# Shorter tail of the last expert pair: earlier keeps, activations and row gating, and a narrow scatter reordered by column half

A Trainium2 kernel in raw Bass, reviewed for correctness before it was run.

## The reference

~~~python
import jax, jax.numpy as jnp
from jax import lax
import numpy as np
D_MODEL = 1024
BATCH = 1
SEQ = 256
DEPTH = 2
CHUNK = 64
Q_BLOCK = 128
EPS = 1e-6
N_MOD = 6
MLA_HEADS = 8
MLA_NOPE = 64
MLA_ROPE = 32
MLA_V = 64
Q_LORA = 256
KV_LORA = 128
ROPE_BASE = 10000.0
SB_HEADS = 8
SB_HEAD_DIM = 64
MLA_WIDTH = MLA_HEADS * MLA_V
SB_WIDTH = SB_HEADS * SB_HEAD_DIM
MIX_WIDTH = MLA_WIDTH + SB_WIDTH
IN_COLS = Q_LORA + KV_LORA + MLA_ROPE + 3 * SB_WIDTH
SPLIT_POINTS = (Q_LORA, Q_LORA + KV_LORA, Q_LORA + KV_LORA + MLA_ROPE,
                Q_LORA + KV_LORA + MLA_ROPE + SB_WIDTH,
                Q_LORA + KV_LORA + MLA_ROPE + 2 * SB_WIDTH)
D_FF = 2560
N_EXPERTS = 8
TOP_K = 2
D_FF_EXPERT = 3584
N_DENSE = (DEPTH + 1) // 2
N_MOE = DEPTH // 2
kernel_name = 'hymba_mla_stickbreaking_moe_adaln_chunk_causal'
def rms_norm(x, g):
    xf = x.astype(jnp.float32)
    y = xf * lax.rsqrt(jnp.mean(xf * xf, axis=-1, keepdims=True) + EPS)
    return (y * g.astype(jnp.float32)).astype(x.dtype)
def apply_rotary(x, cos, sin):
    half = x.shape[-1] // 2
    x1, x2 = x[..., :half], x[..., half:]
    cos = cos.astype(x.dtype)
    sin = sin.astype(x.dtype)
    return jnp.concatenate([x1 * cos - x2 * sin, x2 * cos + x1 * sin], axis=-1)
def swiglu(x, w_gate, w_up, w_down):
    return (jax.nn.silu(x @ w_gate) * (x @ w_up)) @ w_down
def sweep_query_blocks(q, block_fn):
    b, h, s, dq = q.shape
    nb = s // Q_BLOCK
    qb = jnp.moveaxis(q.reshape(b, h, nb, Q_BLOCK, dq), 2, 0)
    out = lax.map(lambda args: block_fn(args[0], args[1]), (qb, jnp.arange(nb)))
    return jnp.moveaxis(out, 0, 2).reshape(b, h, s, out.shape[-1])
def mla_attention(q, k, v):
    scale = (MLA_NOPE + MLA_ROPE) ** -0.5
    key_chunk = jnp.arange(k.shape[2]) // CHUNK
    def block(qblk, i):
        q_chunk = (i * Q_BLOCK + jnp.arange(Q_BLOCK)) // CHUNK
        allowed = key_chunk[None, :] <= q_chunk[:, None]
        logits = jnp.einsum('bhqd,bhkd->bhqk', qblk, k,
                            preferred_element_type=jnp.float32) * scale
        logits = jnp.where(allowed, logits, -jnp.inf)
        p = jax.nn.softmax(logits, axis=-1)
        return jnp.einsum('bhqk,bhkd->bhqd', p.astype(v.dtype), v)
    return sweep_query_blocks(q, block)
def stick_breaking_attention(q, k, v):
    scale = SB_HEAD_DIM ** -0.5
    key_idx = jnp.arange(k.shape[2])
    def block(qblk, i):
        q_idx = i * Q_BLOCK + jnp.arange(Q_BLOCK)
        strict = key_idx[None, :] < q_idx[:, None]
        z = jnp.einsum('bhqd,bhkd->bhqk', qblk, k,
                       preferred_element_type=jnp.float32) * scale
        log_keep = jnp.where(strict, jax.nn.log_sigmoid(-z), 0.0)
        key_axis = log_keep.ndim - 1
        log_stick = lax.cumsum(log_keep, axis=key_axis, reverse=True) - log_keep
        a = jnp.where(strict, jnp.exp(jax.nn.log_sigmoid(z) + log_stick), 0.0)
        return jnp.einsum('bhqk,bhkd->bhqd', a.astype(v.dtype), v)
    return sweep_query_blocks(q, block)
def token_mixer(h, cos, sin, w_in, g_q_lat, w_uq, g_kv_lat, w_ukv, g_grp_mla, g_grp_sb, w_out):
    b, s, _ = h.shape
    proj = h @ w_in
    c_q, c_kv, k_rope, q_sb, k_sb, v_sb = jnp.split(proj, SPLIT_POINTS, axis=-1)
    q = (rms_norm(c_q, g_q_lat) @ w_uq).reshape(b, s, MLA_HEADS, MLA_NOPE + MLA_ROPE)
    q_nope = q[..., :MLA_NOPE]
    q_rope = apply_rotary(q[..., MLA_NOPE:], cos[:, :, None, :], sin[:, :, None, :])
    kv = (rms_norm(c_kv, g_kv_lat) @ w_ukv).reshape(b, s, MLA_HEADS, MLA_NOPE + MLA_V)
    k_nope, v_mla = kv[..., :MLA_NOPE], kv[..., MLA_NOPE:]
    k_rope = apply_rotary(k_rope, cos, sin)
    q_mla = jnp.concatenate([q_nope, q_rope], axis=-1)
    k_mla = jnp.concatenate(
        [k_nope, jnp.broadcast_to(k_rope[:, :, None, :], (b, s, MLA_HEADS, MLA_ROPE))], axis=-1)
    o_mla = mla_attention(q_mla.transpose(0, 2, 1, 3), k_mla.transpose(0, 2, 1, 3),
                          v_mla.transpose(0, 2, 1, 3))
    o_mla = o_mla.transpose(0, 2, 1, 3).reshape(b, s, MLA_WIDTH)
    def heads(t):
        return t.reshape(b, s, SB_HEADS, SB_HEAD_DIM).transpose(0, 2, 1, 3)
    o_sb = stick_breaking_attention(heads(q_sb), heads(k_sb), heads(v_sb))
    o_sb = o_sb.transpose(0, 2, 1, 3).reshape(b, s, SB_WIDTH)
    merged = jnp.concatenate([rms_norm(o_mla, g_grp_mla), rms_norm(o_sb, g_grp_sb)], axis=-1)
    return merged @ w_out
def moe_swiglu(h, w_router, b_router, w_gate, w_up, w_down):
    b, s, d = h.shape
    t = h.reshape(b * s, d)
    logits = (t @ w_router + b_router).astype(jnp.float32)
    top_vals, top_idx = lax.top_k(logits, TOP_K)
    top_w = jax.nn.softmax(top_vals, axis=-1)
    combine = jnp.sum(jax.nn.one_hot(top_idx, N_EXPERTS, dtype=jnp.float32) * top_w[..., None],
                      axis=1).astype(t.dtype)
    out = jnp.zeros_like(t)
    for e in range(N_EXPERTS):
        out = out + combine[:, e:e + 1] * swiglu(t, w_gate[e], w_up[e], w_down[e])
    return out.reshape(b, s, d)
def setup_inputs(seed: int = 0) -> dict:
    key = jax.random.key(seed)
    ks = jax.random.split(key, 24)
    f32 = jnp.float32
    def nrm(k, shape, scale):
        return jax.random.normal(k, shape, f32) * scale
    def gain(k, shape):
        return 1.0 + 0.1 * jax.random.normal(k, shape, f32)
    offset = jax.random.randint(ks[2], (BATCH, 1), 0, 64) * CHUNK
    positions = (offset + jnp.arange(SEQ, dtype=jnp.int32)[None, :]).astype(jnp.int32)
    return {
        'x': nrm(ks[0], (BATCH, SEQ, D_MODEL), 1.0),
        'c': nrm(ks[1], (BATCH, D_MODEL), 1.0),
        'positions': positions,
        'w_ada': nrm(ks[3], (DEPTH, D_MODEL, N_MOD * D_MODEL), 0.5 * D_MODEL ** -0.5),
        'b_ada': nrm(ks[4], (DEPTH, N_MOD * D_MODEL), 0.02),
        'g_mix': gain(ks[5], (DEPTH, D_MODEL)),
        'g_ffn': gain(ks[6], (DEPTH, D_MODEL)),
        'w_in': nrm(ks[7], (DEPTH, D_MODEL, IN_COLS), D_MODEL ** -0.5),
        'g_q_lat': gain(ks[8], (DEPTH, Q_LORA)),
        'w_uq': nrm(ks[9], (DEPTH, Q_LORA, MLA_HEADS * (MLA_NOPE + MLA_ROPE)), Q_LORA ** -0.5),
        'g_kv_lat': gain(ks[10], (DEPTH, KV_LORA)),
        'w_ukv': nrm(ks[11], (DEPTH, KV_LORA, MLA_HEADS * (MLA_NOPE + MLA_V)), KV_LORA ** -0.5),
        'g_grp_mla': gain(ks[12], (DEPTH, MLA_WIDTH)),
        'g_grp_sb': gain(ks[13], (DEPTH, SB_WIDTH)),
        'w_out': nrm(ks[14], (DEPTH, MIX_WIDTH, D_MODEL), MIX_WIDTH ** -0.5),
        'w_ff_gate': nrm(ks[15], (N_DENSE, D_MODEL, D_FF), D_MODEL ** -0.5),
        'w_ff_up': nrm(ks[16], (N_DENSE, D_MODEL, D_FF), D_MODEL ** -0.5),
        'w_ff_down': nrm(ks[17], (N_DENSE, D_FF, D_MODEL), D_FF ** -0.5),
        'w_router': nrm(ks[18], (N_MOE, D_MODEL, N_EXPERTS), D_MODEL ** -0.5),
        'b_router': nrm(ks[19], (N_MOE, N_EXPERTS), 0.01),
        'w_ex_gate': nrm(ks[20], (N_MOE, N_EXPERTS, D_MODEL, D_FF_EXPERT), D_MODEL ** -0.5),
        'w_ex_up': nrm(ks[21], (N_MOE, N_EXPERTS, D_MODEL, D_FF_EXPERT), D_MODEL ** -0.5),
        'w_ex_down': nrm(ks[22], (N_MOE, N_EXPERTS, D_FF_EXPERT, D_MODEL), D_FF_EXPERT ** -0.5),
        'g_final': gain(ks[23], (D_MODEL,)),
    }
def reference(x, c, positions, w_ada, b_ada, g_mix, g_ffn, w_in, g_q_lat, w_uq, g_kv_lat,
              w_ukv, g_grp_mla, g_grp_sb, w_out, w_ff_gate, w_ff_up, w_ff_down, w_router,
              b_router, w_ex_gate, w_ex_up, w_ex_down, g_final):
    half = MLA_ROPE // 2
    inv_freq = ROPE_BASE ** (-jnp.arange(half, dtype=jnp.float32) / half)
    ang = positions.astype(jnp.float32)[..., None] * inv_freq
    cos, sin = jnp.cos(ang), jnp.sin(ang)
    c_act = jax.nn.silu(c)
    for layer in range(DEPTH):
        mod = c_act @ w_ada[layer] + b_ada[layer]
        shift_m, scale_m, gate_m, shift_f, scale_f, gate_f = [
            m[:, None, :] for m in jnp.split(mod, N_MOD, axis=-1)]
        h = rms_norm(x, g_mix[layer]) * (1.0 + scale_m) + shift_m
        mixed = token_mixer(h, cos, sin, w_in[layer], g_q_lat[layer], w_uq[layer],
                            g_kv_lat[layer], w_ukv[layer], g_grp_mla[layer], g_grp_sb[layer],
                            w_out[layer])
        x = x + gate_m * mixed
        h = rms_norm(x, g_ffn[layer]) * (1.0 + scale_f) + shift_f
        if layer % 2 == 0:
            i = layer // 2
            y = swiglu(h, w_ff_gate[i], w_ff_up[i], w_ff_down[i])
        else:
            i = layer // 2
            y = moe_swiglu(h, w_router[i], b_router[i], w_ex_gate[i], w_ex_up[i], w_ex_down[i])
        x = x + gate_f * y
    return rms_norm(x, g_final)
_drawn_inputs = setup_inputs
def setup_inputs(seed=0):
    import zlib
    import numpy as np
    out = dict(_drawn_inputs(seed))
    spreads = {}
    factors = {'g_q_lat': 3.918, 'b_router': 7.861}
    for name, (base, spread) in spreads.items():
        noise = np.random.default_rng([zlib.crc32(name.encode()), seed]).standard_normal(out[name].shape)
        drawn = base * np.exp(spread * noise) if base else spread * noise
        out[name] = __import__('jax').numpy.asarray(drawn.astype(out[name].dtype))
    for name, factor in factors.items():
        out[name] = (out[name] * factor).astype(out[name].dtype)
    return out
~~~

## The kernel before

This version passed the check below.

Parts that the change does not touch are left out, as marked.

~~~python
import math
from contextlib import ExitStack
from itertools import islice
import numpy as np
import concourse.bass as bass
from concourse import mybir
ALU = mybir.AluOpType
ACT = mybir.ActivationFunctionType
AX = mybir.AxisListType
F32 = mybir.dt.float32
F32R = mybir.dt.float32r
I32 = mybir.dt.int32
U32 = mybir.dt.uint32
P = 128
EPS = 1e-6
CHUNK = 64
MASKED = -1e30
ROPE_BASE = 10000.0
EXP_LN = "natural_log_exp_and_others"
ABSENT = 4096.0
RAW = 7
HALF = 64
SPLIT = 3
PAIR_SPLIT = 5
UNIT = 2048
TURN = (6.28125, float(np.float32(0.0019350051879882812)), float(2 * np.pi - 6.28125 - 0.0019350051879882812))
ROUND = 12582912.0
PI_IN = 3.1415925
def trunk_kernel(nc, x_in, c_in, positions, w_ada, b_ada, g_mix, g_ffn, w_in, g_q_lat, w_uq, g_kv_lat,
                 w_ukv, g_grp_mla, g_grp_sb, w_out, w_ff_gate, w_ff_up, w_ff_down, w_router, b_router,
                 w_ex_gate, w_ex_up, w_ex_down, g_final, out):
    L, D, _ = w_ada.shape
    T = x_in.shape[1]
    G = T // P
    KD = D // P
    QL, KVL = g_q_lat.shape[1], g_kv_lat.shape[1]
    MW, SW = g_grp_mla.shape[1], g_grp_sb.shape[1]
    HD = 64
    H = SW // HD
    QW = w_uq.shape[2] // H
    RO = QW - HD
    RH = RO // 2
    LAT = QL + KVL + RO
    FF = w_ff_gate.shape[2]
    E, FE = w_ex_gate.shape[1], w_ex_gate.shape[3]
    FC, EC = FF // 512, FE // 512
# ... lines 47 to 49 left out
    POOL_SUMS = [(0, 6), (0, 7), (0, 8), (1, 10), (1, 11)]
# ... lines 51 to 80 left out
    IN_FF = range(10, 20)
    ada_units = [(l, c, half) for l, c in chunks for half in range(2)]
    FF_FIRST = 3
# ... lines 84 to 160 left out
    NU = len(order)
# ... lines 162 to 165 left out
    PAIRS = E // 2
    COLS = 6
    LAST = EC - 1
    TOGETHER = [tuple(range(c, min(c + 2, EC))) for c in range(0, EC, 2)]
    FINAL = len(TOGETHER) - 1
# ... lines 171 to 184 left out
    ROW_ORDER = (0, 2, 1, 3)
# ... lines 186 to 190 left out
    FIRST_BODY, BODY = len(body[0]), len(body[1])
# ... lines 192 to 196 left out
    with ExitStack() as ctx:
        def sb(name, shape, dt=F32, where=None):
            return (where or ctx).enter_context(nc.sbuf_tensor(name, shape, dt))
        def sem(name):
            return ctx.enter_context(nc.semaphore(name))
        bank = [ctx.enter_context(nc.psum_tensor(f"bank{i}", [P, 512], F32)) for i in range(8)]
# ... lines 203 to 381 left out
        ONE_LAYER = 3
# ... lines 383 to 391 left out
        def _(sp):
# ... lines 393 to 412 left out
            for n in range(2, N0):
                if n == 17:
                    for part, t in ((2, gate_m), (5, gate_f)):
                        sp.dma_start(t[:, :], bias(0, part)).then_inc(bias_in, 16)
                if n == n_ff + 8:
                    sp.wait_ge(x_done, 4)
                    sp.dma_start(gate_m[:, :], bias(1, 2)).then_inc(bias_in, 16)
                if n == n_second + RAW + 1:
                    sp.wait_ge(x_done, 8)
                    sp.dma_start(gate_f[:, :], bias(1, 5)).then_inc(bias_in, 16)
                load(n)
            def load_expert_unit(n, kind, c, half, e):
# ... lines 425 to 454 left out
            for n, (_, who, kind, s, i) in enumerate(body[0]):
                if n < RAW:
                    wait_freed(N0 + n - RAW)
                else:
                    sp.wait_ge(lo_done, S0 + n - RAW + 1)
                if who == "S" and not narrow:
                    narrow.append(expert_at(1, 1))
                load_pair_unit(N0 + n, kind, s, i, 0 if who == "L" else narrow[0])
            with sp.Fori(1, PAIRS) as p:
                wide, narrow, old = expert_at(p * 2, 1), expert_at(p * 2 + 1, 1), expert_at(p * 2 - 1, 1)
                for j, (q, who, kind, s, i) in enumerate(body[1]):
                    sp.wait_ge(lo_done, p * BODY + (S0 + FIRST_BODY - BODY + j - RAW + 1))
                    load_pair_unit(N0 + FIRST_BODY + j, kind, s, i, old if q == 0 else wide if who == "L" else narrow)
            narrow = expert_at(2 * PAIRS - 1, 1)
            for u in last_downs:
                sp.wait_ge(lo_done, S0 + number[u] - RAW + 1)
                load_pair_unit(N0 + number[u], "down", FINAL, u[4], narrow)
            sp.wait_ge(up_added, PAIRS * EC)
            sp.dma_start(final_gain[:, :], g_final.rearrange("(o d) -> o d", o=1).to_broadcast([P, D])).then_inc(final_in, 16)
            sp.wait_ge(place_done, 1)
            more = sp.value_load(full_i[0:1, 0:1])
            with sp.If(more > P):
                with sp.Fori(0, E) as q:
                    e = expert_at(q, 0)
                    for j, (kind, c, half) in enumerate(order):
                        sp.wait_ge(lo_done, q * NU + (S0 + E * NU + j - RAW + 1))
                        load_expert_unit(N0 + j, kind, c, half, e)
            for g in range(G):
# ... lines 483 to 554 left out
        def _(act_e):
# ... lines 556 to 786 left out
            def used(u):
                act_e.wait_ge(split_used, S0 + number[u] + 1)
            def wide_rows(n):
                used((n, "L", "down", FINAL, 1))
                for i in range(2):
                    act_e.activation(ye_hi[:, i * 512:(i + 1) * 512], bank[4 + i][:, :], ACT.Copy,
                                     scale=w_slot[:, 0:1]).then_inc(yel_done, 1)
            def narrow_rows(n):
                used((n, "S", "down", FINAL, 1))
                for i in range(2):
                    act_e.activation(ys_hi[:, i * 512:(i + 1) * 512], bank[6 + i][:, :], ACT.Copy,
                                     scale=w_slot[:, 1:2]).then_inc(yes_done, 1)
            def evacuate_l(n, half):
                act_e.wait_ge(hgl_ready, n * 2 + (half + 1))
# ... lines 801 to 807 left out
            def keep_selection(i, n, ready, dst, done):
                act_e.wait_ge(ready, n + 1)
                act_e.activation(dst[:, :], bank[6 + i][:, 0:T], ACT.Copy).then_inc(done, 1)
                act_e.activation(w_slot[:, i:i + 1], bank[6 + i][:, T:T + 1], ACT.Copy).then_inc(done, 1)
            def high_s(p, s):
                m = len(TOGETHER[s])
                act_e.wait_ge(f_tp, p * len(TOGETHER) + s + 1)
                act_e.activation(f_pack[:, 0:4 * m, 0:HALF], bank[2][:, 0:4 * m * HALF].rearrange("p (k t) -> p k t", t=HALF),
                                 ACT.Copy).then_inc(fhi_done, 1)
            def pair(p):
                def silu_l(s, a):
                    used((p, "L", "gate", s, 2 * len(TOGETHER[s]) - 1))
                    act_e.wait_ge(f_tp, p * len(TOGETHER) + s)
                    act_e.activation(in_blocks(e_act[:, a, :]), by_row_pairs(bank[a][:, :]), ACT.Silu).then_inc(esilu, 1)
                def high_l(s, a):
                    act_e.wait_ge(e_tp, p * EC + (TOGETHER[s][a] + 1))
# ... lines 824 to 826 left out
                def keep_gate(s, a):
                    used((p, "S", "gate", s, 2 * len(TOGETHER[s]) - 1))
                    act_e.activation(g_low[:, a, :], bank[a][:, :], ACT.Copy).then_inc(gate_kept, 1)
                def keep_up(q, s, a):
                    used((q, "S", "up", s, 2 * len(TOGETHER[s]) - 1))
                    act_e.activation(u_low[:, a, :], bank[2 + a][:, :], ACT.Copy).then_inc(up_kept, 1)
                def silu_s(q, s, a):
                    act_e.wait_ge(gate_added, q * EC + (TOGETHER[s][a] + 1))
                    act_e.activation(in_blocks(e_act[:, a, :]), by_row_pairs(bank[a][:, :]), ACT.Silu).then_inc(fsilu, 1)
                for u in body[p]:
                    q, who, kind, s, i = u
                    if number[u] >= 4:
                        pair_hi_of(number[u])
                    mine, m = q == p, len(TOGETHER[s])
                    key = (who, kind)
                    if u == (0, "L", "up", 0, 3):
                        silu_l(0, 0)
                        silu_l(0, 1)
                    if u == (p - 1, "S", "down", FINAL, i) and kind == "down":
                        silu_l(0, i)
                    if mine and key == ("S", "down") and s + 1 < FINAL and i < 2:
                        silu_l(s + 1, i)
                    if u == (p, "S", "down", FINAL - 1, 1):
                        silu_l(FINAL, 0)
                    if mine and s < FINAL and (key, i) == ((("S", "gate"), 3) if s > 0 else (("S", "up"), 0 if p > 0 else 3)):
                        high_l(s, 0)
                        high_l(s, 1)
                    if u == (p, "S", "up", FINAL, 1):
                        high_l(FINAL, 0)
                    if mine and key == ("S", "up") and i == 3:
                        keep_gate(s, 0)
                        keep_gate(s, 1)
                    if u == (p, "L", "down", FINAL, 1):
                        keep_gate(FINAL, 0)
                    if mine and key == ("L", "down") and i == 3:
                        keep_up(p, s, 0)
                        keep_up(p, s, 1)
                    if u == (p, "L", "gate", 0, 1) and p > 0:
                        keep_up(p - 1, FINAL, 0)
                        silu_s(p - 1, FINAL, 0)
                    if mine and key == ("L", "gate") and i == 1 and s > 0:
                        silu_s(p, s - 1, 0)
                        silu_s(p, s - 1, 1)
                    if u == (p, "L", "up", 0, 0) and p > 0:
                        wide_rows(p - 1)
                    if u == (p, "L", "up", 0, 1) and p > 0:
                        high_s(p - 1, FINAL)
                    if mine and key == ("L", "up") and i == 0 and 0 < s < FINAL:
                        high_s(p, s - 1)
                    if u == (p, "S", "down", FINAL - 1, 0):
                        high_s(p, FINAL - 1)
                    if u == (p, "S", "gate", 0, 3) and p > 0:
                        narrow_rows(p - 1)
                    if u == (p, "L", "gate", 1, 3):
                        keep_selection(0, p, tl_ready, sel_t, tl_done)
                        keep_selection(1, p, ts_ready, sel_ts, ts_done)
                    if u == (p, "S", "gate", FINAL, 1) and p + 1 < PAIRS:
                        evacuate_l(p + 1, 0)
                    if u == (p, "L", "down", FINAL, 1) and p + 1 < PAIRS:
                        evacuate_l(p + 1, 1)
                    if u == ((p, "L", "gate", 0, 3) if p > 0 else (0, "L", "up", 0, 3)):
                        evacuate_s(p)
                    if u == last_downs[0]:
                        keep_up(p, FINAL, 0)
                        silu_s(p, FINAL, 0)
                    if u == last_downs[1]:
                        high_s(p, FINAL)
            act_e.preload_act_table(ACT.Silu)
            pair_hi_of(3)
            evacuate_l(0, 0)
            evacuate_l(0, 1)
            for p in range(PAIRS):
                pair(p)
            for i in range(2):
                act_e.wait_ge(row_gated, i + 1)
                act_e.activation(ye_hi[:, i * 512:(i + 1) * 512], e_act[:, i, :], ACT.Copy).then_inc(yel_done, 1)
            act_e.wait_ge(place_done, 1)
            more = act_e.value_load(full_i[0:1, 0:1])
            for i in range(2):
                act_e.wait_ge(row_gated, 2 + i + 1)
                act_e.activation(ys_hi[:, i * 512:(i + 1) * 512], e_act[:, i, :], ACT.Copy).then_inc(yes_done, 1)
            def rest_rows():
                for i in range(2):
                    act_e.activation(ye_hi[:, i * 512:(i + 1) * 512], bank[4 + i][:, :], ACT.Copy).then_inc(x_ye, 1)
            def rest_of_expert(q):
                def used(u):
                    act_e.wait_ge(split_used, q * NU + (S0 + E * NU + at[u] + 1))
                def high_t(c):
                    act_e.wait_ge(x_tp, q * EC + (c + 1))
                    act_e.activation(e_hi[:, 0:4, :], bank[2][:, :].rearrange("p (k t) -> p k t", t=P),
                                     ACT.Copy).then_inc(x_ehi, 1)
                for j, u in enumerate(order):
                    kind, c, half = u
                    hi_of(j, w_hi[:, j % SPLIT, :], q * (16 * NU // RAW) + 16 * ((N0 + E * NU + j) // RAW + 1),
                          q * NU + (S0 + E * NU + max(j - SPLIT + 1, 0)))
                    if u == ("gate", 0, 0):
                        for i in range(2):
# ... lines 924 to 926 left out
                    if u == ("gate", 0, 1):
                        act_e.wait_ge(split_used, q * NU + (S0 + E * NU))
                        rest_rows()
                    if u == ("gate", 1, 0):
                        act_e.wait_ge(x_sw_tp, q + 1)
                        act_e.activation(sel_t[:, :], bank[3][:, 0:T], ACT.Copy).then_inc(x_sw, 1)
                    if (kind, half) == ("up", 1):
                        if c > 0:
                            high_t(c - 1)
                        used(("gate", c, 1))
                        act_e.activation(in_blocks(e_act[:, 0, :]), by_row_pairs(bank[0][:, :]), ACT.Silu).then_inc(x_silu, 1)
                    if u == ("down", LAST, 0):
                        high_t(LAST)
            with act_e.If(more > P):
                with act_e.Fori(0, E) as q:
                    rest_of_expert(q)
                act_e.wait_ge(split_used, S0 + 2 * E * NU)
                rest_rows()
                act_e.wait_ge(x_added, 1)
# ... lines 946 to 953 left out
        def _(dve):
# ... lines 955 to 974 left out
            def split_operand(m, src, parts=range(4)):
                for j in parts:
# ... lines 977 to 985 left out
                    part = slice(2 * j, 2 * j + 2)
                    dve.tensor_copy(h_hi[:, part, :], src[:, part, :]).then_inc(h_done, 1)
                    dve.wait_ge(h_done, 10 * m + 2 * j + 3)
                    dve.tensor_tensor(h_lo[:, part, :], src[:, part, :], h_hi[:, part, :].bitcast(F32),
# ... lines 990 to 1065 left out
            for l in range(L):
                m = ONE_LAYER * l
                RM = 4 if l == 0 else IN_FF.stop
# ... lines 1069 to 1222 left out
                for c in range(2):
                    cs = slice(c * 512, (c + 1) * 512)
                    for g in range(G):
# ... lines 1226 to 1233 left out
                        link(dve.tensor_tensor(part, part, gate_m[:, cs], ALU.mult))
                        dve.tensor_tensor(x[:, g, cs], x[:, g, cs], part, ALU.add).then_inc(x_done, 1)
                    if (l, c) == (0, 0):
                        dve.wait_ge(crossed, 10)
# ... lines 1238 to 1333 left out
            def split_l(n, half):
                dve.wait_ge(hgl_high, n * 2 + (half + 1))
                part = slice(4 * half, 4 * half + 4)
                dve.tensor_tensor(hg_lo[:, part, :], bank[1 if n > 0 else 6 + half][:, :].rearrange("p (k t) -> p k t", t=P),
                                  hg_hi[:, part, :].bitcast(F32), ALU.subtract).then_inc(hgl_done, 1)
            def select(slot, done):
                for g in range(G):
# ... lines 1341 to 1354 left out
            link(dve.tensor_reduce(rank, under, AX.X, ALU.add))
            link(dve.tensor_scalar(spot, rank, PAIRS - 0.5, 1.0 - E, ALU.is_ge, ALU.mult))
            link(dve.scalar_tensor_tensor(out=spot, in0=rank, scalar=2.0, in1=spot, op0=ALU.mult, op1=ALU.add))
            link(dve.tensor_tensor(pick, across_row(spot), across_col(slot_no[:, 0:n7]), ALU.is_equal))
# ... lines 1359 to 1393 left out
            def wide_low_rows(n):
                for i in range(2):
                    c = slice(i * 512, (i + 1) * 512)
                    dve.wait_ge(yel_done, n * 2 + (i + 1))
                    dve.scalar_tensor_tensor(out=ye_lo[:, c], in0=bank[4 + i][:, :], scalar=w_slot[:, 0:1],
                                             in1=ye_hi[:, c].bitcast(F32), op0=ALU.mult, op1=ALU.subtract).then_inc(yll_done, 1)
            def narrow_low_rows(n):
                for i in range(2):
                    c = slice(i * 512, (i + 1) * 512)
                    dve.wait_ge(yes_done, n * 2 + (i + 1))
                    dve.scalar_tensor_tensor(out=ys_lo[:, c], in0=bank[6 + i][:, :], scalar=w_slot[:, 1:2],
                                             in1=ys_hi[:, c].bitcast(F32), op0=ALU.mult, op1=ALU.subtract).then_inc(yls_done, 1)
            def split_s(n):
                dve.wait_ge(hgs_high, n + 1)
                dve.tensor_tensor(gs_pack[:, :, HALF:P], bank[3 if n > 0 else 5][:, :].rearrange("p (k t) -> p k t", t=HALF),
                                  gs_pack[:, :, 0:HALF].bitcast(F32), ALU.subtract).then_inc(hgs_done, 1)
            def gate_row(n, i):
                g, half = i // 2, i % 2
                cs = slice(half * 512, (half + 1) * 512)
                dve.wait_ge(sc_ready, n * 4 + 4)
                dve.tensor_tensor(gated_row[:, i, :], bank[4 + i][:, :], gate_f[:, cs], ALU.mult).then_inc(acc_done, 1)
            def sum_row(n, i):
                g, half = i // 2, i % 2
                cs = slice(half * 512, (half + 1) * 512)
                dve.wait_ge(acc_done, n * 4 + i + 1)
                dve.tensor_tensor(x[:, g, cs], x[:, g, cs], gated_row[:, i, :], ALU.add).then_inc(row_added, 1)
            def low_s(p, s):
                m = len(TOGETHER[s])
                dve.wait_ge(fhi_done, p * len(TOGETHER) + s + 1)
                dve.tensor_tensor(f_pack[:, 0:4 * m, HALF:P], bank[2][:, 0:4 * m * HALF].rearrange("p (k t) -> p k t", t=HALF),
                                  f_pack[:, 0:4 * m, 0:HALF].bitcast(F32), ALU.subtract).then_inc(flo_done, 1)
            def gated_s(p, s):
                for a, c in enumerate(TOGETHER[s]):
                    dve.wait_ge(fsilu, p * EC + (c + 1))
                    dve.wait_ge(up_added, p * EC + (c + 1))
                    dve.tensor_tensor(in_blocks(e_act[:, a, :]), in_blocks(e_act[:, a, :]), by_row_pairs(bank[2 + a][:, :]),
                                      ALU.mult).then_inc(fact_done, 1)
            def pair(p):
                def gated_l(s, a):
                    m = len(TOGETHER[s])
                    dve.wait_ge(esilu, p * EC + (TOGETHER[s][a] + 1))
                    dve.wait_ge(split_used, S0 + number[p, "L", "up", s, 2 * m - 1] + 1)
                    dve.tensor_tensor(in_blocks(e_act[:, a, :]), in_blocks(e_act[:, a, :]),
                                      by_row_pairs(bank[2 + a if s < FINAL else 3][:, :]), ALU.mult).then_inc(ea_done, 1)
                def low_l(s, a):
                    dve.wait_ge(ehi_done, p * EC + (TOGETHER[s][a] + 1))
                    dve.tensor_tensor(e_lo[:, 4 * a:4 * a + 4, :],
                                      bank[turned_l(p, s, a)][:, :].rearrange("p (k t) -> p k t", t=P),
                                      e_hi[:, 4 * a:4 * a + 4, :].bitcast(F32), ALU.subtract).then_inc(elo_done, 1)
                for u in body[p]:
                    q, who, kind, s, i = u
                    if number[u] >= 4:
                        pair_lo_of(number[u])
                    mine, m = q == p, len(TOGETHER[s])
                    key = (who, kind)
                    if mine and key == ("S", "down") and s + 1 < FINAL and i == 3:
                        gated_l(s + 1, 0)
                        gated_l(s + 1, 1)
                    if u == (p, "S", "down", FINAL - 1, 3):
                        gated_l(FINAL, 0)
                    if u == (p, "S", "gate", 0, 1 if p > 0 else 3):
                        gated_l(0, 0)
                        gated_l(0, 1)
                    if mine and s < FINAL and (key, i) == ((("S", "gate"), 3) if s > 0 else (("S", "up"), 0 if p > 0 else 3)):
                        low_l(s, 0)
                        low_l(s, 1)
                    if u == (p, "S", "up", FINAL, 1):
                        low_l(FINAL, 0)
                    if mine and key == ("L", "gate") and i == 1 and s > 0:
                        gated_s(p, s - 1)
                    if u == (p, "L", "gate", 0, 3) and p > 0:
                        gated_s(p - 1, FINAL)
                    if u == (p, "L", "up", 0, 0) and p > 0:
                        wide_low_rows(p - 1)
                    if u == (p, "L", "up", 0, 1) and p > 0:
                        low_s(p - 1, FINAL)
                    if mine and key == ("L", "up") and i == 0 and 0 < s < FINAL:
                        low_s(p, s - 1)
                    if u == (p, "S", "down", FINAL - 1, 0):
                        low_s(p, FINAL - 1)
                    if u == (p, "S", "gate", 0, 3) and p > 0:
                        narrow_low_rows(p - 1)
# ... lines 1476 to 1483 left out
                        sum_row(p - 1, 1)
                    if u == (p, "L", "gate", 1, 2) and p > 0:
                        sum_row(p - 1, 2)
                    if u == (p, "L", "gate", 1, 3) and p > 0:
                        sum_row(p - 1, 3)
                    if u == (p, "S", "gate", FINAL, 1) and p + 1 < PAIRS:
                        split_l(p + 1, 0)
                    if u == (p, "L", "down", FINAL, 1) and p + 1 < PAIRS:
                        split_l(p + 1, 1)
                    if u == ((p, "L", "gate", 0, 3) if p > 0 else (0, "L", "up", 0, 3)):
                        split_s(p)
                    if u == (p, "S", "up", 1, 0) and p + 1 < PAIRS:
                        dve.wait_ge(tl_ready, p + 1)
                        dve.tensor_copy(now[:, :], place[:, bass.ds(p * 2 + 2, 1), 0:4]).then_inc(now_done, 1)
                        dve.wait_ge(now_done, p * 2 + 1)
                        select(now, sell_done)
                    if u == (p, "S", "up", 2, 0) and p + 1 < PAIRS:
                        dve.wait_ge(ts_ready, p + 1)
                        dve.tensor_copy(now_s[:, :], place[:, bass.ds(p * 2 + 3, 1), 0:4]).then_inc(now_done, 1)
                        dve.wait_ge(now_done, p * 2 + 2)
                        select_twice(now_s)
                    if u == last_downs[0]:
                        gated_s(p, FINAL)
                    if u == last_downs[1]:
                        low_s(p, FINAL)
            dve.wait_ge(gate_done, 8)
            for p in range(PAIRS):
                pair(p)
            def add_sum(done):
                gb = gate_f[:, :].rearrange("p (o d) -> p o d", o=1).to_broadcast([P, G, D])
                dve.tensor_tensor(acc[:, :, :], acc[:, :, :], gb, ALU.mult).then_inc(fin_acc, 1)
                dve.wait_ge(fin_acc, done + 1)
                dve.tensor_tensor(x[:, :, :], x[:, :, :], acc[:, :, :], ALU.add).then_inc(fin_acc, 1)
                dve.wait_ge(fin_acc, done + 2)
            def gated_rows(b, w):
                for i in range(2):
                    dve.scalar_tensor_tensor(out=e_act[:, i, :], in0=bank[b + i][:, :], scalar=w_slot[:, w:w + 1],
                                             in1=gate_f[:, i * 512:(i + 1) * 512], op0=ALU.mult, op1=ALU.mult).then_inc(row_gated, 1)
            def low_of_gated(dst, hi, copied, done):
                for i in range(2):
                    c = slice(i * 512, (i + 1) * 512)
                    dve.wait_ge(copied, 2 * (PAIRS - 1) + i + 1)
                    dve.tensor_tensor(dst[:, c], e_act[:, i, :], hi[:, c].bitcast(F32), ALU.subtract).then_inc(done, 1)
            dve.wait_ge(f_tp, PAIRS * len(TOGETHER))
            dve.wait_ge(split_used, S0 + number[PAIRS - 1, "L", "down", FINAL, 1] + 1)
            gated_rows(4, 0)
            low_of_gated(ye_lo, ye_hi, yel_done, yll_done)
            dve.wait_ge(place_done, 1)
            more = dve.value_load(full_i[0:1, 0:1])
            dve.wait_ge(yll_done, 2 * PAIRS)
            dve.wait_ge(split_used, S0 + number[last_downs[1]] + 1)
            gated_rows(6, 1)
            low_of_gated(ys_lo, ys_hi, yes_done, yls_done)
            dve.wait_ge(row_added, 4 * (PAIRS - 1))
            for i in range(4):
                g, half = i // 2, i % 2
                cs = slice(half * 512, (half + 1) * 512)
                dve.wait_ge(sc_ready, 4 * (PAIRS - 1) + i + 1)
                dve.tensor_tensor(x[:, g, cs], bank[i][:, :], x[:, g, cs], ALU.add).then_inc(fin_x, 1)
            def rest_low_rows(n):
                for i in range(2):
                    c = slice(i * 512, (i + 1) * 512)
                    dve.wait_ge(x_ye, n * 2 + (i + 1))
                    dve.tensor_tensor(ye_lo[:, c], bank[4 + i][:, :], ye_hi[:, c].bitcast(F32),
                                      ALU.subtract).then_inc(x_yl, 1)
            def rest_add_rows(n):
                for i in range(4):
# ... lines 1551 to 1555 left out
            def rest_of_expert(q):
                def used(u):
                    dve.wait_ge(split_used, q * NU + (S0 + E * NU + at[u] + 1))
                def gated(c):
                    dve.wait_ge(x_silu, q * EC + (c + 1))
                    used(("up", c, 1))
                    dve.tensor_tensor(in_blocks(e_act[:, 0, :]), in_blocks(e_act[:, 0, :]), by_row_pairs(bank[1][:, :]), ALU.mult).then_inc(x_ea, 1)
                def low_t(c):
                    dve.wait_ge(x_ehi, q * EC + (c + 1))
                    dve.tensor_tensor(e_lo[:, 0:4, :], bank[2][:, :].rearrange("p (k t) -> p k t", t=P),
                                      e_hi[:, 0:4, :].bitcast(F32), ALU.subtract).then_inc(x_elo, 1)
                for j, u in enumerate(order):
                    kind, c, half = u
                    lo_of(j, w_hi[:, j % SPLIT, :], w_lo[:, j % SPLIT, :], q * NU + (S0 + E * NU + j + 1))
                    if u == ("gate", 0, 0):
                        for i in range(2):
                            dve.wait_ge(x_high, q * 2 + (i + 1))
                            part = slice(4 * i, 4 * i + 4)
                            dve.tensor_tensor(hg_lo[:, part, :], bank[6 + i][:, :].rearrange("p (k t) -> p k t", t=P),
                                              hg_hi[:, part, :].bitcast(F32), ALU.subtract).then_inc(x_hg, 1)
                    if u == ("gate", 0, 1):
                        rest_low_rows(q)
# ... lines 1578 to 1617 left out
        def _(pe):
# ... lines 1619 to 1719 left out
            for l in range(L):
                m = ONE_LAYER * l
                RM = 4 if l == 0 else IN_FF.stop
# ... lines 1723 to 1995 left out
            def scatter(n):
                pe.wait_ge(yll_done, n * 2 + 2)
                pe.wait_ge(yls_done, n * 2 + 2)
                for i in range(4):
                    g, half = i // 2, i % 2
# ... lines 2001 to 2004 left out
                    mm(bank[4 + i][:, :], sel_ts[:, ts], ys_lo[:, cs], start=False, stop=True,
                       skip_group_check=True).then_inc(sc_ready, 1)
            def pair(p):
                def unit(u):
                    n = number[u]
                    pe.wait_ge(hi_done, S0 + n + 1)
                    k = 4 if u[3] == FINAL and u[2] != "down" else 2
                    f = lambda w: w[n % PAIR_SPLIT].rearrange("p (k n) -> p k n", k=k)
                    return f(pair_hi), f(pair_lo)
                def low_parts(u):
                    pe.wait_ge(lo_done, S0 + number[u] + 1)
                def tiles(s, i):
                    m = len(TOGETHER[s])
# ... lines 2018 to 2059 left out
                def turn_s(q, s):
                    for a, c in enumerate(TOGETHER[s]):
                        pe.wait_ge(fact_done, q * EC + (c + 1))
                    for a, c in enumerate(TOGETHER[s]):
                        for t in range(4):
                            o = (4 * a + t) * HALF
                            last = pe.transpose(bank[2][:, o:o + HALF], e_act[0:HALF, a, t * P:(t + 1) * P],
                                                ident[0:HALF, 0:HALF])
                    last.then_inc(f_tp, 1)
                def down_l(s, i):
                    wh, wl = unit((p, "L", "down", s, i))
# ... lines 2071 to 2099 left out
                for s, chunks_of in enumerate(TOGETHER):
# ... lines 2101 to 2122 left out
                    if before_s > 0:
                        pe.wait_ge(flo_done, p * S4 + s)
                        if s == 1:
                            pe.wait_ge(tl_done, p * 2 + 2)
                            pe.wait_ge(ts_done, p * 2 + 2)
                        for i in range(2 * len(TOGETHER[old[1]])):
                            down_s(*old, i)
                            if (s, i) == (FINAL, 1) and p + 1 < PAIRS:
                                gather_l(p + 1, 0)
                    pe.wait_ge(esilu, p * EC + (chunks_of[-1] + 1))
# ... lines 2133 to 2136 left out
                    for i in range(n):
                        into_s("gate", s, i, (0, 1))
                        if s == 0 and p > 0 and i == 1:
                            turn_l(0)
                        if (s, i) == (FINAL, 1) and p + 1 < PAIRS:
                            pe.wait_ge(hgl_done, p * 2 + 3)
                            gather_l(p + 1, 1)
# ... lines 2144 to 2160 left out
                    for i in range(n):
                        down_l(s, i)
                        if i == 0 and s < FINAL:
                            add_gate(s)
                        if i == 0 and s == FINAL and p + 1 < PAIRS:
                            gather_s(p + 1)
                        if i == (0 if s == FINAL else 1):
                            add_up(s)
                        if (s, i) == (0, 2):
                            if p > 0:
                                pe.wait_ge(acc_done, p * 4)
                            selection(6, sel, now, tl_ready)
                            selection(7, sel_s, now_s, ts_ready)
                if p == PAIRS - 1:
                    turn_s(p, FINAL)
                    pe.wait_ge(flo_done, PAIRS * S4)
                    for i in range(2):
                        down_s(p, FINAL, i)
            pe.wait_ge(ym_done, 2)
            gather_l(0, 0)
            pe.wait_ge(ym_done, 4)
            gather_l(0, 1)
            pe.wait_ge(shift_ready, 2)
            for p in range(PAIRS):
                pair(p)
            pe.wait_ge(yll_done, 2 * PAIRS)
            for i in range(4):
                ts, cs = slice(i // 2 * P, (i // 2 + 1) * P), slice(i % 2 * 512, (i % 2 + 1) * 512)
                mm(bank[i][:, :], sel_t[:, ts], ye_hi[:, cs], start=True, stop=False, skip_group_check=True)
                mm(bank[i][:, :], sel_t[:, ts], ye_lo[:, cs], start=False, stop=False, skip_group_check=True)
            pe.wait_ge(yls_done, 2 * PAIRS)
            for i in range(4):
                ts, cs = slice(i // 2 * P, (i // 2 + 1) * P), slice(i % 2 * 512, (i % 2 + 1) * 512)
                mm(bank[i][:, :], sel_ts[:, ts], ys_hi[:, cs], start=False, stop=False, skip_group_check=True)
                mm(bank[i][:, :], sel_ts[:, ts], ys_lo[:, cs], start=False, stop=True,
                   skip_group_check=True).then_inc(sc_ready, 1)
            def rest_gather(n):
                pe.wait_ge(x_sel, n * 2 + 2)
                for k in range(KD):
                    for g in range(G):
                        last = mm(bank[6 + k // 4][:, (k % 4) * P:(k % 4 + 1) * P], y[:, g, k * P:(k + 1) * P], sel[:, g, :],
                                  start=(k % 4 == 0 and g == 0), stop=g == 1, skip_group_check=True)
                    if k % 4 == 3:
                        last.then_inc(x_hg_ready, 1)
            def rest_scatter(n):
                pe.wait_ge(x_yl, n * 2 + 2)
                pe.wait_ge(x_sw, n + 1)
                for i in range(4):
                    g, half = i // 2, i % 2
                    if i >= 2:
                        pe.wait_ge(x_acc, n * 4 + (i - 1))
                    for part in (ye_hi, ye_lo):
                        last = mm(bank[6 + i % 2][:, :], sel_t[:, g * P:(g + 1) * P], part[:, half * 512:(half + 1) * 512],
                                  start=part is ye_hi, stop=part is ye_lo, skip_group_check=True)
                    last.then_inc(x_sc, 1)
            def rest_of_expert(q):
                def unit(u):
                    j = at[u]
                    pe.wait_ge(lo_done, q * NU + (S0 + E * NU + j + 1))
                    sl = j % SPLIT
                    k = 2 if u[0] == "down" else 4
                    f = lambda w: w[:, sl, :].rearrange("p (k n) -> p k n", k=k)
                    return f(w_hi), f(w_lo)
                def into(kind, c, b):
                    for half in range(2):
# ... lines 2226 to 2233 left out
                def act_t(c):
# ... lines 2235 to 2237 left out
                    for a in range(4):
                        last = pe.transpose(bank[2][:, a * P:(a + 1) * P], e_act[:, 0, a * P:(a + 1) * P], ident[:, :])
                    last.then_inc(x_tp, 1)
                def down(c, pair_of):
# ... lines 2242 to 2279 left out
_INS = ["x", "c", "positions", "w_ada", "b_ada", "g_mix", "g_ffn", "w_in", "g_q_lat", "w_uq", "g_kv_lat", "w_ukv",
        "g_grp_mla", "g_grp_sb", "w_out", "w_ff_gate", "w_ff_up", "w_ff_down", "w_router", "b_router", "w_ex_gate",
        "w_ex_up", "w_ex_down", "g_final"]
def kernel(**inputs):
# ... lines 2284 to 2287 left out
    for name in _INS:
        a = np.ascontiguousarray(inputs[name])
        arrays[f"in_{name}"] = a
        args.append(nc.dram_tensor(f"in_{name}", a.shape, mybir.dt.from_np(a.dtype), kind="ExternalInput").ap())
    shape = inputs["x"].shape
    out = nc.dram_tensor("out_trunk", shape, F32, kind="ExternalOutput").ap()
# ... lines 2294 to 2297 left out
~~~

## The change

The change shortens the serial tail after the last pair of experts. ScalarE keeps the last narrow gate and up sums and runs the last narrow SiLU one unit sooner. VectorE runs the narrow product before the low split of the first remaining down unit, and gates the finished wide rows between the two remaining down units. TensorE starts the final narrow scatter as soon as the first 512-column half of the narrow rows is ready, and still releases the four output banks in order 0 to 3.

~~~diff
--- before.py
+++ after.py
@@ -855,9 +855,9 @@
                         high_l(FINAL, 0)
                     if mine and key == ("S", "up") and i == 3:
                         keep_gate(s, 0)
                         keep_gate(s, 1)
-                    if u == (p, "L", "down", FINAL, 1):
+                    if u == (p, "L", "down", FINAL, 1 if p + 1 < PAIRS else 0):
                         keep_gate(FINAL, 0)
                     if mine and key == ("L", "down") and i == 3:
                         keep_up(p, s, 0)
                         keep_up(p, s, 1)
@@ -885,9 +885,9 @@
                     if u == (p, "L", "down", FINAL, 1) and p + 1 < PAIRS:
                         evacuate_l(p + 1, 1)
                     if u == ((p, "L", "gate", 0, 3) if p > 0 else (0, "L", "up", 0, 3)):
                         evacuate_s(p)
-                    if u == last_downs[0]:
+                    if u == (PAIRS - 1, "L", "down", FINAL, 1):
                         keep_up(p, FINAL, 0)
                         silu_s(p, FINAL, 0)
                     if u == last_downs[1]:
                         high_s(p, FINAL)
@@ -1421,8 +1421,12 @@
                 m = len(TOGETHER[s])
                 dve.wait_ge(fhi_done, p * len(TOGETHER) + s + 1)
                 dve.tensor_tensor(f_pack[:, 0:4 * m, HALF:P], bank[2][:, 0:4 * m * HALF].rearrange("p (k t) -> p k t", t=HALF),
                                   f_pack[:, 0:4 * m, 0:HALF].bitcast(F32), ALU.subtract).then_inc(flo_done, 1)
+            def gated_rows(b, w):
+                for i in range(2):
+                    dve.scalar_tensor_tensor(out=e_act[:, i, :], in0=bank[b + i][:, :], scalar=w_slot[:, w:w + 1],
+                                             in1=gate_f[:, i * 512:(i + 1) * 512], op0=ALU.mult, op1=ALU.mult).then_inc(row_gated, 1)
             def gated_s(p, s):
                 for a, c in enumerate(TOGETHER[s]):
                     dve.wait_ge(fsilu, p * EC + (c + 1))
                     dve.wait_ge(up_added, p * EC + (c + 1))
@@ -1441,8 +1445,14 @@
                                       bank[turned_l(p, s, a)][:, :].rearrange("p (k t) -> p k t", t=P),
                                       e_hi[:, 4 * a:4 * a + 4, :].bitcast(F32), ALU.subtract).then_inc(elo_done, 1)
                 for u in body[p]:
                     q, who, kind, s, i = u
+                    if u == last_downs[0]:
+                        gated_s(p, FINAL)
+                    if u == last_downs[1]:
+                        dve.wait_ge(split_used, S0 + number[PAIRS - 1, "L", "down", FINAL, 1] + 1)
+                        gated_rows(4, 0)
+                        low_s(p, FINAL)
                     if number[u] >= 4:
                         pair_lo_of(number[u])
                     mine, m = q == p, len(TOGETHER[s])
                     key = (who, kind)
@@ -1501,12 +1511,8 @@
                         dve.wait_ge(ts_ready, p + 1)
                         dve.tensor_copy(now_s[:, :], place[:, bass.ds(p * 2 + 3, 1), 0:4]).then_inc(now_done, 1)
                         dve.wait_ge(now_done, p * 2 + 2)
                         select_twice(now_s)
-                    if u == last_downs[0]:
-                        gated_s(p, FINAL)
-                    if u == last_downs[1]:
-                        low_s(p, FINAL)
             dve.wait_ge(gate_done, 8)
             for p in range(PAIRS):
                 pair(p)
             def add_sum(done):
@@ -1514,20 +1520,13 @@
                 dve.tensor_tensor(acc[:, :, :], acc[:, :, :], gb, ALU.mult).then_inc(fin_acc, 1)
                 dve.wait_ge(fin_acc, done + 1)
                 dve.tensor_tensor(x[:, :, :], x[:, :, :], acc[:, :, :], ALU.add).then_inc(fin_acc, 1)
                 dve.wait_ge(fin_acc, done + 2)
-            def gated_rows(b, w):
-                for i in range(2):
-                    dve.scalar_tensor_tensor(out=e_act[:, i, :], in0=bank[b + i][:, :], scalar=w_slot[:, w:w + 1],
-                                             in1=gate_f[:, i * 512:(i + 1) * 512], op0=ALU.mult, op1=ALU.mult).then_inc(row_gated, 1)
             def low_of_gated(dst, hi, copied, done):
                 for i in range(2):
                     c = slice(i * 512, (i + 1) * 512)
                     dve.wait_ge(copied, 2 * (PAIRS - 1) + i + 1)
                     dve.tensor_tensor(dst[:, c], e_act[:, i, :], hi[:, c].bitcast(F32), ALU.subtract).then_inc(done, 1)
-            dve.wait_ge(f_tp, PAIRS * len(TOGETHER))
-            dve.wait_ge(split_used, S0 + number[PAIRS - 1, "L", "down", FINAL, 1] + 1)
-            gated_rows(4, 0)
             low_of_gated(ye_lo, ye_hi, yel_done, yll_done)
             dve.wait_ge(place_done, 1)
             more = dve.value_load(full_i[0:1, 0:1])
             dve.wait_ge(yll_done, 2 * PAIRS)
@@ -2187,14 +2186,23 @@
             for i in range(4):
                 ts, cs = slice(i // 2 * P, (i // 2 + 1) * P), slice(i % 2 * 512, (i % 2 + 1) * 512)
                 mm(bank[i][:, :], sel_t[:, ts], ye_hi[:, cs], start=True, stop=False, skip_group_check=True)
                 mm(bank[i][:, :], sel_t[:, ts], ye_lo[:, cs], start=False, stop=False, skip_group_check=True)
+            def narrow_part(i, part, last):
+                ts, cs = slice(i // 2 * P, (i // 2 + 1) * P), slice(i % 2 * 512, (i % 2 + 1) * 512)
+                return mm(bank[i][:, :], sel_ts[:, ts], part[:, cs], start=False, stop=last, skip_group_check=True)
+            pe.wait_ge(yes_done, 2 * PAIRS - 1)
+            narrow_part(0, ys_hi, False)
+            narrow_part(2, ys_hi, False)
+            pe.wait_ge(yls_done, 2 * PAIRS - 1)
+            narrow_part(0, ys_lo, True).then_inc(sc_ready, 1)
+            pe.wait_ge(yes_done, 2 * PAIRS)
+            narrow_part(1, ys_hi, False)
             pe.wait_ge(yls_done, 2 * PAIRS)
-            for i in range(4):
-                ts, cs = slice(i // 2 * P, (i // 2 + 1) * P), slice(i % 2 * 512, (i % 2 + 1) * 512)
-                mm(bank[i][:, :], sel_ts[:, ts], ys_hi[:, cs], start=False, stop=False, skip_group_check=True)
-                mm(bank[i][:, :], sel_ts[:, ts], ys_lo[:, cs], start=False, stop=True,
-                   skip_group_check=True).then_inc(sc_ready, 1)
+            narrow_part(1, ys_lo, True).then_inc(sc_ready, 1)
+            narrow_part(2, ys_lo, True).then_inc(sc_ready, 1)
+            narrow_part(3, ys_hi, False)
+            narrow_part(3, ys_lo, True).then_inc(sc_ready, 1)
             def rest_gather(n):
                 pe.wait_ge(x_sel, n * 2 + 2)
                 for k in range(KD):
                     for g in range(G):
~~~

## The check

The check is the build for the chip, then a run in the instruction-level simulator with its race detector on. The run must end, and the outputs must be finite and agree with the reference within bounds. The ways it can end:

A. it passes
B. a data race: two accesses to the same memory (SBUF, PSUM or DRAM) that nothing orders, a PSUM bank conflict among them
C. a semaphore race: a wait that different increments can meet, or an increment or clear that is not ordered with a wait and can change what the wait sees
D. deadlock or hang: instructions wait on each other for ever, whether the build finds the cycle, the simulator stops, or the run times out
E. NaN or inf turns up in an output or on the way
F. wrong values: finite, but they differ from the reference by more than the check allows
G. a read of memory that was never written or still holds another tile's data, or an access out of bounds
H. the build refuses the kernel: no space, an operand or instruction that the hardware rules do not allow, or a check of the builder such as low-precision accumulation
I. the chip stops the program with an error

## The review, before the run

`EC` is 7, `TOGETHER` has four steps, `FINAL` is 3 and `PAIRS` is 4. Call the unit `(3, "L", "down", FINAL, 0)` n. Then n+1 is its second half, and n+2 and n+3 are `last_downs`.

**e_act in the tail (least trust).** The final narrow activation lies in `e_act[0:HALF, 0, :]`. `gated_s(p, FINAL)` writes it and raises `fact_done` to 28. TensorE's `turn_s(p, FINAL)` waits for that, transposes `e_act[0:HALF, a, t * P:(t + 1) * P]` for a = 0, and then raises `f_tp` to 16.

`gated_rows(4, 0)` reuses the same buffer with `out=e_act[:, i, :]`, over all 128 partitions and 512 columns. The old code put `dve.wait_ge(f_tp, PAIRS * len(TOGETHER))` in front of it. The new code has only `dve.wait_ge(split_used, S0 + number[PAIRS - 1, "L", "down", FINAL, 1] + 1)`.

That count is met by `down_l(FINAL, 1)`. On TensorE this precedes `if p == PAIRS - 1: turn_s(p, FINAL)`, so it says nothing about the transposes.

Other possible edges from TensorE back to VectorE:
- `low_s(p, FINAL)` waits `fhi_done`, which rests on ACT's `f_tp` wait in `high_s`. It stands after `gated_rows`, so it comes too late.
- `pair_lo_of(n+2)` depends on the hi part of n+2. ACT produces that after `silu_s` and before `high_s(p, FINAL)`, which is at n+3.
- Reuse of the five split slots for n+2 concerns unit n-3, long before `turn_s`.
- `fact_done` runs from VectorE to TensorE, the wrong direction for this hazard.

So the write of `e_act[:, 0, :]` and the transposes' read of it are unordered. A low split of a 2048-column unit lies between `gated_s` and `gated_rows`, so the transposes will usually finish first. That is timing, not order. With bad timing, the narrow product is replaced by wide rows before it is transposed.

**Earlier keeps on ACT.** `keep_gate(FINAL, 0)` at n still waits for S gate FINAL 1 through `used`, so the write of `g_low` stays behind the earlier `add_gate(2)` on TensorE. `keep_up` and `silu_s` at n+1 keep their waits on `split_used` and on `gate_added` 28. The add matmuls need only hi and lo parts up to n+1, which are already issued. No cycle is visible.

**VectorE order and deadlock.** `gated_s` before the low split of n+2 waits for `fsilu` 28 and `up_added` 28. Neither needs the lo part of n+2. `low_s` before the low split of n+3 waits for ACT, whose hi of n+3 needs only slot n-2 freed. TensorE waits for `flo_done` 16 before the last downs. This is live.

**row_gated and wide rows.** `gated_rows(4, 0)` makes increments 1 and 2, and `gated_rows(6, 1)` makes 3 and 4, matching ACT's waits. Banks 4 and 5 are complete at the `split_used` wait. The second reuse of `e_act` is still behind `yll_done` 8.

**Narrow scatter.** `yes_done` is 6 after three pairs, so 7 means columns 0:512 and 8 means the rest; `yls_done` counts the same way. Banks 0 and 2 use the first half, and banks 1 and 3 the second. Each bank still receives `ys_hi` once and `ys_lo` once. `sc_ready` rises for banks 0, 1, 2, 3 in order, as `4 * (PAIRS - 1) + i + 1` expects. VectorE reads a finished bank while TensorE writes others.

**PSUM.** The wide scatter still waits `yll_done` 8, which follows `low_s` in VectorE order, so the reads of bank 2 are finished. The Trainium skill's PSUM page says a matmul without `first_mm` adds where the written bit is set; the wide matmuls with `start=True` set those bits first.

**Numerics, shapes and build.** Operands, shapes and dtypes are unchanged; only the order moves.

Chances: A 7%, B 86%, C 1%, D 2%, E 0.5%, F 2%, G 0.5%, H 0.5%, I 0.5%.

Forecast: B

## The result

The version failed with a data race.

~~~text
RaceCondition: Single-core race (core 0)
WRITE(e_act) without proper synchronization with prior op READ(e_act) which is PE instruction #6341, but this WRITE is only synchronized with PE instructions through #6340.
Prior Instruction I-14092 :  PE Matmult wait:S[fact_done]>=28 out=[dt.float32@bank2_set:[[512, 128], [1, 64]]] in=[dt.float32@ident_set:[[128, 64], [1, 64]], dt.float32@e_act_set:[[1024, 64], [1, 128]]] start_tensor_calc=True stop_tensor_calc=True is_transpose=True tile_size=(64, 128) tile_position=(0, 0) 
Current Instruction I-6223 : DVE TensorScalarPtr wait:S[split_used]>=388 out=[dt.float32@e_act_set:[[1024, 128], [1, 512]]] in=[dt.float32@bank4_set:[[512, 128], [1, 512]], dt.float32@w_slot_set:[[2, 128], [1, 1]], dt.float32@gate_f_set:[[1024, 128], [1, 512]]] op0=AluOpType.mult reverse0=False op1=AluOpType.mult reverse1=False apply_transpose=False is_tensor_scalar_addr=False is_scalar_tensor_tensor=True is_tensor_tensor_scan=False negate_second_output=False  update:S[row_gated]++1
~~~

## The repair

A later version passed the same check. Against the failing version:

~~~diff
--- before.py
+++ after.py
@@ -1443,18 +1443,19 @@
                     dve.wait_ge(ehi_done, p * EC + (TOGETHER[s][a] + 1))
                     dve.tensor_tensor(e_lo[:, 4 * a:4 * a + 4, :],
                                       bank[turned_l(p, s, a)][:, :].rearrange("p (k t) -> p k t", t=P),
                                       e_hi[:, 4 * a:4 * a + 4, :].bitcast(F32), ALU.subtract).then_inc(elo_done, 1)
                 for u in body[p]:
                     q, who, kind, s, i = u
                     if u == last_downs[0]:
                         gated_s(p, FINAL)
                     if u == last_downs[1]:
+                        dve.wait_ge(f_tp, PAIRS * len(TOGETHER))
                         dve.wait_ge(split_used, S0 + number[PAIRS - 1, "L", "down", FINAL, 1] + 1)
                         gated_rows(4, 0)
                         low_s(p, FINAL)
                     if number[u] >= 4:
                         pair_lo_of(number[u])
                     mine, m = q == p, len(TOGETHER[s])
                     key = (who, kind)
                     if mine and key == ("S", "down") and s + 1 < FINAL and i == 3:
                         gated_l(s + 1, 0)
~~~

## Why

**The fault.** The change moved `gated_rows(4, 0)` from behind the loop `for p in range(PAIRS): pair(p)` into it, at `if u == last_downs[1]:`. Two waits had stood directly in front of it, and only one came along:

- kept: `dve.wait_ge(split_used, S0 + number[PAIRS - 1, "L", "down", FINAL, 1] + 1)`
- dropped: `dve.wait_ge(f_tp, PAIRS * len(TOGETHER))`

`gated_rows` writes `out=e_act[:, i, :]`. At that point `e_act` still holds the last narrow activation, which TensorE has to transpose.

**The order of events.** `EC` is 3584 // 512 = 7, so `TOGETHER` has four steps, `FINAL` is 3, and the last step holds only chunk 6.

On VectorE the new code runs in this order:
1. `gated_s(p, FINAL)` writes `e_act[:, 0, :]` and brings `fact_done` to 3 * 7 + 6 + 1 = 28.
2. The low split of the first last-down unit runs.
3. `gated_rows(4, 0)` waits on `split_used` and writes `e_act`.

On TensorE, `down_l(s, i)` for the last wide unit comes first. Then `if p == PAIRS - 1:` runs `turn_s(p, FINAL)`, which waits for `fact_done` 28 and transposes `e_act[0:HALF, a, t * P:(t + 1) * P]`.

The message shows both ends. The prior read is a PE transpose with `wait:S[fact_done]>=28`, `e_act` as input and bank 2 as output. The write is a DVE `TensorScalarPtr` with `wait:S[split_used]>=388`, reading bank 4. That makes it `i = 0` of `gated_rows(4, 0)`. It writes 128 partitions by 512 columns, and the transpose reads 64 partitions by 128 columns of the same part.

The message says the write is ordered only through PE instruction #6340, while the read is #6341. This fits the code: the count 388 belongs to the last wide down unit, and the next thing TensorE does is the transpose. The `i = 1` write goes to `e_act[:, 1, :]`, which these transposes do not read.

No other edge comes in time. ACT's `high_s` waits for `f_tp`, and `low_s(p, FINAL)` waits for ACT through `fhi_done`. But `low_s` stands after `gated_rows`.

**The repair.** It adds one line in front of the write: `dve.wait_ge(f_tp, PAIRS * len(TOGETHER))`, which is 4 * 4 = 16. `turn_s` raises `f_tp` once per step and pair, with `last.then_inc(f_tp, 1)` on its last transpose. The sixteenth increment is therefore that of `turn_s` for the last pair and `FINAL`. The Trainium skill's page "TensorE: Matmul & The Clock Gate" says matmuls complete in program order, so the earlier transposes are finished too.

This is a real cure. It puts back the missing edge from reader to writer.

It also stays live. VectorE has already issued `gated_s`, which `turn_s` needs, and in TensorE's order `turn_s` comes before `pe.wait_ge(flo_done, PAIRS * S4)`. The repaired version passed.

The diff touches nothing else. The earlier `keep_gate`, `keep_up` and `silu_s` on ACT, the earlier `gated_s`, and the regrouped narrow scatter all stayed in the version that passed.

**Not settled.** Putting `low_s(p, FINAL)` before `gated_rows(4, 0)` should also order the write, through `fhi_done`; not run. No run shows whether the transposes would in fact have read overwritten data.

## On a chip

Yes, it could do harm: TensorE and VectorE have separate instruction streams, and if the write lands before the transposes have read, gated wide rows replace the last narrow activation and the output can be wrong. This rests on the code and on the Trainium skill's page "Trainium Architecture — The Big Picture", which calls unsynchronised access to the same memory a real hazard; how often the timing would go wrong is not shown.

## The review in hindsight

The review was right in letter and place. The deciding step was to ask what the surviving wait proves: the `split_used` count "is met by `down_l(FINAL, 1)`. On TensorE this precedes `if p == PAIRS - 1: turn_s(p, FINAL)`, so it says nothing about the transposes." It then closed the other routes from TensorE to VectorE one by one, including `low_s`, which "comes too late".

One remark has no support: "so the transposes will usually finish first". `gated_s` needs `up_added` 28, which `add_up(s)` can supply after the first `FINAL` wide down unit. So `fact_done` may reach 28 before `down_l` of the second unit ends. If VectorE is then held at the `split_used` wait, #6340 frees the write just as TensorE reaches #6341. The window may be tighter than the review says; no timing is shown.

## What to carry to other kernels

When an operation is moved earlier, list every wait that stood in front of its old place, and for each one dropped, name the access on the other engine that it ordered. A wait that stays says nothing of what the signalling engine does after that increment; here the read was the very next TensorE instruction. In a scratch buffer with a second use, the new write must be ordered after every read of the old contents, directly or through another engine, and an edge that arrives through a later instruction does not count.
